# A change to a kernel

A Trainium2 kernel in Tile. Each change is traced through the code before it is run; then its result is given, and at the end why.

## The inputs

From the reference program:

~~~python
D_MODEL = 1024
BATCH = 1
SEQ = 256
DEPTH = 1
HEAD_DIM = 64
BRANCH_WIDTH = D_MODEL // 2
N_BRANCHES = 4
N_HEADS = BRANCH_WIDTH // HEAD_DIM
SSM_HEADS = N_HEADS
SSM_GROUPS = 2
SSM_STATE = 128
SSM_CONV = 4
SSM_CHUNK = 256
SSM_BC = SSM_GROUPS * SSM_STATE
SSM_CONV_DIM = BRANCH_WIDTH + 2 * SSM_BC
MOBA_BLOCK = 256
MOBA_TOPK = 3
MOBA_Q_CHUNK = 64
FOX_Q_BLOCK = 128
SWA_WINDOW = 128
SWA_KV_HEADS = 2
REL_BUCKETS = 32
REL_MAX_EXACT = REL_BUCKETS // 2
REL_MAX_DISTANCE = 1024
N_BIAS_HEADS = 2 * N_HEADS
D_FF = 256 * math.ceil(8 * D_MODEL / 3 / 256)
NORM_EPS = 1e-6
SPLIT_SIZES = (
    BRANCH_WIDTH,
    SSM_CONV_DIM,
    SSM_HEADS,
    3 * BRANCH_WIDTH,
    3 * BRANCH_WIDTH,
    N_HEADS,
    BRANCH_WIDTH,
    2 * SWA_KV_HEADS * HEAD_DIM,
    N_BRANCHES * D_MODEL,
)
D_IN_PROJ = sum(SPLIT_SIZES)
SPLIT_POINTS = [int(v) for v in np.cumsum(SPLIT_SIZES)[:-1]]
DEPTH_2 = 2
N_MIXERS = 2
HG_HEADS = 8
HG_DK = D_MODEL // HG_HEADS
HG_CHUNK = 64
def setup_inputs(seed=0):
    out = dict(first_inputs(seed))
    for name, value in second_inputs(seed + 1).items():
        if name != "x":
            out[name + "_2"] = value
    return out
def setup_inputs(seed=0):
    import zlib
    import numpy as np
    out = dict(_drawn_inputs(seed))
    spreads = {}
    factors = {'conv_b': 3.041,
     'sinks': 2.7,
     'norm_mix_2': 2.747,
     'norm_ffn_2': 3.103,
     'norm_final_2': 8.113,
     'hgrn_lb_2': 7.265,
     'hgrn_norm_2': 4.163,
     'lru_conv_b_2': 8.106,
     'lru_ba_2': 64.0,
     'lru_bx_2': 60.647}
    for name, (base, spread) in spreads.items():
        noise = np.random.default_rng([zlib.crc32(name.encode()), seed]).standard_normal(out[name].shape)
        drawn = base * np.exp(spread * noise) if base else spread * noise
        out[name] = jnp.asarray(drawn.astype(out[name].dtype))
    for name, factor in factors.items():
        out[name] = (out[name] * factor).astype(out[name].dtype)
    return out
~~~

## The kernel

This version passes the check below. Parts that the changes do not touch are left out, as marked.

~~~python
from contextlib import ExitStack
import numpy as np
import concourse.bass as bass
import concourse.tile as tile
from concourse import mybir
from concourse.masks import make_identity
F32 = mybir.dt.float32
F32R = mybir.dt.float32r
I32 = mybir.dt.int32
AF = mybir.ActivationFunctionType
ALU = mybir.AluOpType
AX = mybir.AxisListType
P = 128
D = 1024
S = 256
FF = 2816
EPS = 1e-6
NEG = -1.0e30
NV = 383
BUCKET_START = list(range(17)) + [21, 27, 35, 46, 59, 77, 99, 128, 166, 216]
def bucket_onehot():
    m = np.zeros((33, 2, NV), np.float32)
    for v in range(NV):
        d = 255 - v
        b = sum(1 for s in BUCKET_START if s <= max(d, 0)) - 1
        for g, lim in enumerate((256, 128)):
            if 0 <= d < lim:
                m[b, g, v] = 1.0
            else:
                m[32, g, v] = 1.0
    return m
COLS = [("norm_mix", 8), ("norm_ffn", 8), ("norm_final", 8), ("norm_mix_2", 16), ("norm_ffn_2", 16), ("conv_w", 32),
# ... lines 33 to 59 left out
class Build:
    def __init__(self, tc, a):
        self.tc, self.nc, self.a = tc, tc.nc, a
        self.uid = 0
        self.turn = 0
        self.share = 0
        self.parts = 2
    def nm(self, s):
        self.uid += 1
        return f"{s}_{self.uid}"
    def acc(self):
        return self.ps_acc.tile([P, 512], F32, tag="acc", name=self.nm("acc"))
    def tp(self):
        return self.ps_tp.tile([P, 512], F32, tag="tp", name=self.nm("tp"))
    def split(self, hi, lo, src, eng=None):
        self.nc.scalar.copy(hi, src)
        (eng or self.nc.vector).tensor_tensor(lo, src, hi.bitcast(F32), op=ALU.subtract)
    def split_scaled(self, hi, lo, src, col):
        self.nc.scalar.activation(hi, src, AF.Copy, scale=col)
        self.nc.vector.scalar_tensor_tensor(lo, src, col, hi.bitcast(F32), op0=ALU.mult, op1=ALU.subtract)
    def weights(self, dmas, nk, ncols):
        nc = self.nc
        raw = self.wraw.tile([P, 2048], F32, tag="raw", name=self.nm("raw"))
# ... lines 83 to 85 left out
        step = max(1, min(nk, 1024 // ncols))
        for k0 in range(0, nk, step):
            n = min(step, nk - k0)
            hi = self.wspl.tile([P, 1024], F32R, tag="whi", name=self.nm("whi"))
            lo = self.wspl.tile([P, 1024], F32R, tag="wlo", name=self.nm("wlo"))
# ... lines 91 to 95 left out
    def split_engine(self):
        self.turn += 1
        return self.nc.gpsimd if self.share and self.turn % self.share == 0 else self.nc.vector
    def wunit(self, w, k0, nk, c0, ncols):
        src = w[k0 * P:(k0 + nk) * P, c0:c0 + ncols].rearrange("(k p) c -> p k c", p=P)
        n = self.parts
        self.parts = 1
        def load(r3):
            for i in range(n):
                ks = slice(i * nk // n, (i + 1) * nk // n)
                self.nc.sync.dma_start(r3[:, ks], src[:, ks])
        return self.weights(load, nk, ncols)
    def mm3(self, ps, sh, sl, mh, ml, start, stop):
        mm = self.nc.tensor.matmul
        mm(ps, sh, mh, start=start, stop=False)
        mm(ps, sh, ml, start=False, stop=False)
        mm(ps, sl, mh, start=False, stop=stop)
    def gemm_a(self, hk, w, chunks, apart=0):
        K = len(hk)
        ps = [[self.acc() for _ in range(2)] for _ in chunks]
        nk = 2048 // max(c[1] for c in chunks)
        nk = 8 if nk >= 8 else 4
        late = []
        for k0 in range(0, K, nk):
            n = min(nk, K - k0)
            for ci, (c0, ncols) in enumerate(chunks):
                wk = self.wunit(w, k0, n, c0, ncols)
                for t in range(2):
                    for k in range(n):
                        if t and k0 >= K - apart:
                            late.append((ci, k0 + k, ncols, wk[k]))
                        else:
                            self.mm_a(ps[ci][t], t, hk, k0 + k, ncols, wk[k])
        for ci, k, ncols, wk in late:
            self.mm_a(ps[ci][1], 1, hk, k, ncols, wk)
        return ps
    def mm_a(self, ps, t, hk, k, ncols, wk):
        ts = slice(t * P, (t + 1) * P)
        h, l = hk[k]
        self.mm3(ps[:, :ncols], h[:, ts], l[:, ts], *wk, k == 0, k == len(hk) - 1)
    def gemm_b(self, hk, w, c0, nblk):
        wk = self.wunit(w, 0, 8, c0, nblk * P)
        return [self.block_b(hk, wk, slice(b * P, (b + 1) * P)) for b in range(nblk)]
    def block_b(self, hk, wk, cs):
        n, m = len(hk), cs.stop - cs.start
        ps = self.acc()[:m, :S]
        for k in range(n):
            self.mm3(ps, wk[k][0][:, cs], wk[k][1][:, cs], hk[k][0], hk[k][1], k == 0, k == n - 1)
        return ps
    def norm_input(self, x, n, t, wcol, hi, lo, ss):
        nc = self.nc
        xc = x[:, t, n * 512:(n + 1) * 512]
        junk = self.tmp.tile([P, 512], F32, tag="junk", name=self.nm("junk"), bufs=1)
        if ss is not None:
            nc.scalar.activation(junk, xc, AF.Square, accum_out=ss[:, t, n:n + 1])
        ps = self.tp()
        for j in range(4):
            nc.tensor.transpose(ps[:, j * P:(j + 1) * P], xc[:, j * P:(j + 1) * P], self.ident)
        tsc = self.tmp.tile([P, 4, P], F32, tag="tsc", name=self.nm("tsc"))
        nc.vector.tensor_tensor(tsc, ps.rearrange("p (k c) -> p k c", k=4),
                                wcol[:, n * 4:(n + 1) * 4].unsqueeze(2).to_broadcast([P, 4, P]), op=ALU.mult)
        sl = slice(t * P, (t + 1) * P)
        self.split(hi[n][:, :, sl], lo[n][:, :, sl], tsc)
    def new_h(self):
        hi = [self.hp.tile([P, 4, S], F32R, tag=f"hh{n}", name=self.nm("hh")) for n in range(2)]
        lo = [self.hp.tile([P, 4, S], F32R, tag=f"hl{n}", name=self.nm("hl")) for n in range(2)]
        hk = [(hi[n][:, j], lo[n][:, j]) for n in range(2) for j in range(4)]
        return hi, lo, hk
    def stat(self):
        return self.small.tile([P, 2, 2], F32, tag="ss", name=self.nm("ss"))
    def rstd(self, ss, scale=1.0 / D):
        nc = self.nc
        r = self.small.tile([P, 2], F32, tag="rstd", name=self.nm("rstd"))
        nc.vector.tensor_tensor(r, ss[:, :, 0], ss[:, :, 1], op=ALU.add)
        self.rsqrt(r, r, scale)
        return r
    def rsqrt(self, out, sumsq, scale):
        nc = self.nc
        nc.vector.tensor_scalar(out, sumsq, scale, EPS, op0=ALU.mult, op1=ALU.add)
        self.invsqrt(out)
    def invsqrt(self, v):
        self.nc.gpsimd.tensor_tensor(v, v, self.mhalf.to_broadcast(list(v.shape)), op=ALU.pow)
    def row(self, r):
        made = []
        def get():
            if not made:
                made.append(self.make_row(r))
            return made[0]
        return get
    def make_row(self, r):
        nc = self.nc
        ps = self.tp()
        for t in range(2):
            dg = self.tmp.tile([P, P], F32, tag="dg", name=self.nm("dg"))
            nc.vector.tensor_scalar(dg, self.ident, r[:, t:t + 1], None, op0=ALU.mult)
            nc.tensor.matmul(ps[:, t * P:(t + 1) * P], self.ones, dg, start=True, stop=True)
        rr = self.small.tile([P, S], F32, tag="rrow", name=self.nm("rrow"))
        nc.scalar.copy(rr, ps[:, :S])
        return rr
    def to_T(self, src, hi, lo, t, nblk=4, scale=None, c0=0):
        nc = self.nc
        ps = self.tp()
# ... lines 198 to 201 left out
        if scale is None:
            self.split(h, l, p3)
        elif len(scale) == 1:
            self.split_scaled(h, l, p3, scale[0])
        else:
            for j in range(nblk):
                self.split_scaled(h[:, j], l[:, j], p3[:, j], scale[j])
    def constants(self):
        nc, a, c = self.nc, self.a, self.const
        self.ident = c.tile([P, P], F32, name="ident")
        make_identity(nc, self.ident)
        self.mhalf = c.tile([P, 1], F32, name="mhalf")
        nc.vector.memset(self.mhalf, -0.5)
        self.ones = c.tile([P, P], F32, name="ones")
        nc.vector.memset(self.ones, 1.0)
        self.ones_r = c.tile([P, P], F32R, name="ones_r")
        nc.vector.tensor_copy(self.ones_r, self.ones)
        self.cmask = c.tile([P, 3, P], F32, name="cmask")
# ... lines 220 to 224 left out
        pc = c.tile([P, sum(n for _, n in COLS)], F32, name="pcol")
# ... lines 226 to 230 left out
    def bcast_row(self, ap, n, pool, tag):
        t = pool.tile([P, n], F32, tag=tag, name=self.nm(tag))
        self.nc.gpsimd.dma_start(t, bass.AP(ap.tensor, ap.offset, [[0, P], [1, n]]))
        return t
    def swiglu(self, hk, r, wg, g0, wu, u0, wd, x, finish, apart=0):
        nc = self.nc
        with self.tc.tile_pool(name=self.nm("ffn"), bufs=1) as fp:
            ah = fp.tile([P, FF // P, S], F32R, name=self.nm("ah"))
            al = fp.tile([P, FF // P, S], F32R, name=self.nm("al"))
            for c0 in range(0, FF, 512):
                n = min(512, FF - c0)
                psg, psu = self.gemm_pair(hk, wg, g0 + c0, wu, u0 + c0, n, early=c0 == 0)
                for t in range(2):
                    sg = fp.tile([P, 512], F32, tag="sg", name=self.nm("sg"), bufs=3)
                    pr = fp.tile([P, 512], F32, tag="pr", name=self.nm("pr"), bufs=3)
# ... lines 246 to 250 left out
            for n in range(2):
                (ps,) = self.gemm_a(ak, wd, [(n * 512, 512)], apart=apart if n else 0)
                self.residual(x, n, ps, finish)
    def gemm_pair(self, hk, wg, g0, wu, u0, n, early):
        if not early:
            return self.gemm_a(hk, wg, [(g0, n)])[0], self.gemm_a(hk, wu, [(u0, n)])[0]
        ps = [[self.acc() for _ in range(2)] for _ in range(2)]
        for k0 in (0, 4):
            for i, (w, c0) in enumerate(((wg, g0), (wu, u0))):
                wk = self.wunit(w, k0, 4, c0, n)
                for t in range(2):
                    ts = slice(t * P, (t + 1) * P)
                    for k in range(4):
                        h, l = hk[k0 + k]
                        self.mm3(ps[i][t][:, :n], h[:, ts], l[:, ts], *wk[k],
                                 k0 + k == 0, k0 + k == 7)
        return ps
    def residual(self, x, n, ps, finish):
        for t in range(2):
            xc = x[:, t, n * 512:(n + 1) * 512]
            self.nc.vector.tensor_tensor(xc, ps[t], xc, op=ALU.add)
            finish(n, t)
    def mixer(self, hk, r, rr, x, finish):
        nc, a, tc = self.nc, self.a, self.tc
        w_in = a["w_in"][0]
        with tc.tile_pool(name="yT", bufs=3) as ytp, tc.tile_pool(name="att", bufs=1) as at, \
                tc.tile_pool(name="mdram", bufs=1, space=bass.MemoryType.DRAM) as dr:
            yT = []
            def new_yT():
                h = ytp.tile([P, 4, S], F32R, tag="yh", name=self.nm("yh"))
                l = ytp.tile([P, 4, S], F32R, tag="yl", name=self.nm("yl"))
                yT.append([(h[:, j], l[:, j]) for j in range(4)])
                return h, l
            skew = dr.tile([2, 8, P, NV], F32, name="skew")
            def skew_bias():
                oh = at.tile([33, 2, NV], F32, tag="pt", name="oh", bufs=1)
                nc.gpsimd.dma_start(oh, a["onehot"])
                rb = self.col["rel_bias"][0:33]
                for g in range(2):
                    ps = self.tp()
                    nc.tensor.matmul(ps[:8, :NV], rb[:, g * 8:(g + 1) * 8], oh[:, g], start=True, stop=True)
                    rv = at.tile([8, NV], F32, tag="y", name=self.nm("rv"), bufs=1)
                    nc.vector.tensor_copy(rv, ps[:8, :NV])
                    nc.gpsimd.dma_start(skew[g], rv.unsqueeze(1).to_broadcast([8, P, NV]))
            mb = ExitStack()
            mp = mb.enter_context(tc.tile_pool(name="mamba", bufs=1))
            Q = 40
            wk = self.weights(lambda r3: nc.sync.dma_start(r3, a["w_heads"]), 8, Q)
            ps = self.block_b(hk, wk, slice(0, Q))
            hc = self.col["heads"][:Q]
            sm = at.tile([Q, 2], F32, name="sm")
# ... lines 302 to 305 left out
            v, e = (mp.tile([Q, S], F32, tag="mt", name=self.nm("dt"), bufs=2) for _ in range(2))
            w, d = (mp.tile([Q, S], F32, tag="cv", name=self.nm("dt"), bufs=2) for _ in range(2))
            sp, ac = (mp.tile([Q, S], F32, name=f"dt{i}") for i in range(2))
            nc.vector.tensor_tensor(v, ps[:Q], rr()[:Q], op=ALU.mult)
            nc.vector.tensor_scalar(v, v, hc[:, 0:1], sm[:, 0:1], op0=ALU.add, op1=ALU.mult)
            self.softplus(sp, v, e, w, d)
            nc.vector.tensor_scalar(e, sp, sm[:, 1:2], None, op0=ALU.mult)
            nc.vector.tensor_tensor_scan(ac, self.ones[:Q, 0:1].to_broadcast([Q, S]), e, 0.0, op0=ALU.mult, op1=ALU.add)
            acd = dr.tile([Q, S], F32, name="acd")
            nc.gpsimd.dma_start(acd, ac)
            tcol = at.tile([P, 2, 2, Q], F32, name="tcol")
# ... lines 317 to 325 left out
            def rows4(h0):
                rw = mp.tile([P, 4, S], F32, tag="rows", name=self.nm("rows"), bufs=1)
                nc.gpsimd.dma_start(rw, bass.AP(acd.tensor, acd.offset + h0 * S, [[0, P], [S, 4], [1, S]]))
                return rw
            self.mamba(hk, r, rr, w_in, mp, rows4, dtc, acol, new_yT(), skew_bias)
            mb.close()
            def bias4(g, heads):
                t = at.tile([P, 4, 384], F32, tag="bias", name=self.nm("bias"), bufs=1)
                i = 0
                for h0, n in heads:
                    base = skew[g, h0]
                    nc.gpsimd.dma_start(t[:, i:i + n, P:], bass.AP(base.tensor, base.offset + 127,
                                                                [[NV - 1, P], [P * NV, n], [1, S]]))
                    i += n
                return t
            def forget4(gi):
                t = at.tile([P, 4, 384], F32, tag="bias", name=self.nm("bias"), bufs=1)
                nc.gpsimd.dma_start(t[:, :, P:], bass.AP(acd.tensor, acd.offset + (32 + 4 * gi) * S,
                                                       [[0, P], [S, 4], [1, S]]))
                for i in range(4):
                    h = 4 * gi + i
                    nc.scalar.activation(t[:, i, :P], t[:, i, P:2 * P], AF.Identity, scale=-1.0, bias=ccol[:, 0, h:h + 1])
                    nc.scalar.activation(t[:, i, P:], t[:, i, P:], AF.Identity, scale=-1.0, bias=ccol[:, 1, h:h + 1])
                for c0 in (0, 2 * P):
                    nc.gpsimd.affine_select(t[:, :, c0:c0 + P], t[:, :, c0:c0 + P], pattern=[[0, 4], [-1, P]],
                                            compare_op=ALU.is_ge, fill=NEG, base=0, channel_multiplier=1)
                return t
            def load_qkv(c0):
                out = []
                for i in range(2):
                    t = at.tile([P, 4, S], F32, tag="qk", name=self.nm("qk"), bufs=3)
                    for u in range(2):
                        for b, ps in enumerate(self.gemm_b(hk, w_in, c0 + i * 512 + u * 256, 2)):
                            nc.vector.tensor_tensor(t[:, 2 * u + b], ps, rr(), op=ALU.mult)
                    out.append(t)
                v = at.tile([P, 2, 512], F32, tag="v", name=self.nm("v"), bufs=1)
                (ps,) = self.gemm_a(hk, w_in, [(c0 + 1024, 512)])
                for t in range(2):
                    nc.scalar.activation(v[:, t], ps[t], AF.Copy, scale=r[:, t:t + 1])
                return out[0], out[1], v
            qT, kT, v = load_qkv(1544)
            self.attention(at, qT, lambda j: kT[:, j], lambda t, h: v[:, t, h * 64:(h + 1) * 64],
                           lambda gi: bias4(0, [(4 * gi, 4)]), 2 * P, None, False, new_yT())
            gts = {}
            gp = tc.tile_pool(name="gates", bufs=1)
# ... lines 371 to 374 left out
            qT3 = at.tile([P, 4, S], F32, tag="qk", name=self.nm("qk"), bufs=3)
            pq = [self.acc() for _ in range(4)]
            for k0 in (0, 4):
                raw = self.wraw.tile([P, 2048], F32, tag="raw", name=self.nm("raw"))
                nc.sync.dma_start(raw.rearrange("p (k c) -> p k c", k=4),
                                  w_in[k0 * P:(k0 + 4) * P, 4624:5136].rearrange("(k p) c -> p k c", p=P))
                for u in range(2):
                    hi = self.wspl.tile([P, 1024], F32R, tag="whi", name=self.nm("whi"))
                    lo = self.wspl.tile([P, 1024], F32R, tag="wlo", name=self.nm("wlo"))
                    for k in range(2):
                        ks, rs = (slice((o + k) * 512, (o + k + 1) * 512) for o in (0, 2 * u))
                        self.split(*(v[:, ks].rearrange("p (j g c) -> p g j c", j=4, g=2) for v in (hi, lo)),
                                   raw[:, rs].rearrange("p (g j c) -> p g j c", g=2, j=4))
                    for j in range(4):
# ... lines 389 to 391 left out
            for j in range(4):
                nc.vector.tensor_tensor(qT3[:, j], pq[j][:, :S], rr(), op=ALU.mult)
            kd = at.tile([P, S], F32, name="kd")
            for ps in self.gemm_b(hk, w_in, 5136, 1):
                nc.vector.tensor_tensor(kd, ps, rr(), op=ALU.mult)
            dv = at.tile([P, 2, P], F32, name="dv")
            def gate_tile(i):
                if i not in gts:
                    gts[i] = gpool.tile([P, 2, D], F32, tag="gate", name=self.nm("gate"), bufs=3)
                return gts[i]
            def gate_evict(ps, c0, n, skip=0):
                for t in range(2):
                    c = c0
                    while c < c0 + n:
                        i, o = divmod(c, D)
                        m = min(D - o, c0 + n - c)
                        nc.scalar.activation(gate_tile(i)[:, t, o:o + m], ps[t][:, skip + c - c0:skip + c - c0 + m],
                                             AF.Sigmoid, scale=r[:, t:t + 1])
                        c += m
            (ps,) = self.gemm_a(hk, w_in, [(5264, 320)])
# ... lines 412 to 419 left out
            acc = gpool.tile([P, 2, D], F32, name="bacc")
            sh, sl = [], []
            for i in range(4):
# ... lines 423 to 426 left out
                for n in range(2):
                    if i == 3:
                        sh.append(ytp.tile([P, 4, S], F32R, tag="yh", name=self.nm("sh")))
                        sl.append(ytp.tile([P, 4, S], F32R, tag="yl", name=self.nm("sl")))
                    (ps,) = self.gemm_a(yT[i], a["w_branch"][0, i], [(n * 512, 512)])
                    for t in range(2):
# ... lines 433 to 436 left out
                        else:
                            tm = gpool.tile([P, 512], F32, tag="gtm", name=self.nm("gtm"), bufs=1)
# ... lines 439 to 447 left out
    def softplus(self, out, v, e, w, d):
        nc = self.nc
        nc.vector.scalar_tensor_tensor(e, v, -1.0, v, op0=ALU.mult, op1=ALU.min)
        nc.scalar.activation(e, e, AF.Exp)
        nc.vector.tensor_scalar(w, e, 1.0, None, op0=ALU.add)
        nc.scalar.activation(out, w, AF.Ln)
        nc.vector.tensor_scalar(d, w, -1.0, None, op0=ALU.add)
        nc.vector.tensor_tensor(d, e, d, op=ALU.subtract)
        nc.vector.tensor_tensor(out, out, d, op=ALU.add)
        nc.vector.scalar_tensor_tensor(out, v, 0.0, out, op0=ALU.max, op1=ALU.add)
    def conv4(self, out, xin, wcol, bcol):
        nc = self.nc
        nc.vector.tensor_scalar(out, xin[:, 0:S], wcol[0], bcol, op0=ALU.mult, op1=ALU.add)
        for k in range(1, 4):
            nc.vector.scalar_tensor_tensor(out, xin[:, k:k + S], wcol[k], out, op0=ALU.mult, op1=ALU.add)
    def mamba(self, hk, r, rr, w_in, mp, rows4, dtc, acol, yT, then):
        nc, a = self.nc, self.a
        cw, cb = self.col["conv_w"], self.col["conv_b"]
        xsT = mp.tile([P, 4, S], F32, tag="x4", name="xsT")
        bcT = mp.tile([P, 4, S], F32, name="bcT")
        for b in (4, 6, 0, 2):
            for j, ps in enumerate(self.gemm_b(hk, w_in, 512 + b * P, 2)):
                blk = b + j
                xin = mp.tile([P, S + 3], F32, tag="xin", name=self.nm("xin"), bufs=2)
                nc.gpsimd.memset(xin[:, 0:3], 0.0)
                nc.vector.tensor_tensor(xin[:, 3:], ps, rr(), op=ALU.mult)
                cv = mp.tile([P, S], F32, tag="cv", name=self.nm("cv"), bufs=2)
                self.conv4(cv, xin, [cw[:, k * 8 + blk:k * 8 + blk + 1] for k in range(4)], cb[:, blk:blk + 1])
                nc.scalar.activation(bcT[:, blk - 4] if blk >= 4 else xsT[:, blk], cv, AF.Silu)
        then()
        cbm = []
        for g in range(2):
# ... lines 480 to 483 left out
            c = mp.tile([P, 384], F32, tag="cbm", name=self.nm("cbm"), bufs=2)
            nc.vector.tensor_tensor(c, ps[:, :384], self.cmask.rearrange("p a b -> p (a b)"), op=ALU.mult)
            cbm.append(c)
        xs = mp.tile([P, 2, 512], F32, name="xs")
        xc = mp.tile([P, 2, 512], F32, name="xc")
# ... lines 489 to 496 left out
        zs = mp.tile([P, 2, 512], F32, tag="x4", name="zs")
# ... lines 498 to 500 left out
        for h in range(8):
            if h % 4 == 0:
                rw = rows4(h)
            R = rw[:, h % 4]
            m = mp.tile([P, 384], F32, tag="mt", name=self.nm("mt"), bufs=2)
# ... lines 506 to 508 left out
            nc.vector.tensor_tensor(m, m, cbm[h // 4], op=ALU.mult)
            hs = slice(h * 64, (h + 1) * 64)
            nc.tensor.matmul(y0[:, hs], m[:, 0:P], xc[:, 0, hs], start=True, stop=True)
            nc.tensor.matmul(y1[:, hs], m[:, P:2 * P], xc[:, 0, hs], start=True, stop=False)
            nc.tensor.matmul(y1[:, hs], m[:, 2 * P:], xc[:, 1, hs], start=False, stop=True)
        dsk = self.col["d_skip"]
        ssa = self.small.tile([P, 2], F32, tag="ssa", name="ssa")
        ra = self.small.tile([P, 2], F32, tag="ra", name="ra")
        for t, y in enumerate((y0, y1)):
# ... lines 518 to 520 left out
            nc.vector.tensor_tensor(xs[:, t], xs[:, t], zs[:, t], op=ALU.mult)
            nc.scalar.activation(xc[:, t], xs[:, t], AF.Square, accum_out=ssa[:, t:t + 1])
            nw = self.col["ssm_norm_w"]
            self.to_T(xs[:, t], yT[0], yT[1], t, 4, scale=[nw[:, j:j + 1] for j in range(4)])
        self.rsqrt(ra, ssa, 1.0 / 512)
        self.rstd_a = [ra[:, t:t + 1] for t in range(2)]
    def attention(self, at, qT, kT, v, bias, own0, sinks, split_heads, yT):
        nc = self.nc
        y = at.tile([P, 2, 512], F32, tag="y", name=self.nm("y"), bufs=1)
        for gi in range(2):
            bt = bias(gi)
            sp = at.tile([P, 4, 384], F32, tag="sp", name=self.nm("sp"), bufs=2)
            if split_heads:
                sel = lambda par: slice(2 * par, 2 * par + 2)
                idx = lambda par, jj: 2 * par + jj
                head = lambda i: 4 * (i // 2) + 2 * gi + i % 2
            else:
                sel = lambda par: slice(par, 4, 2)
                idx = lambda par, jj: 2 * jj + par
                head = lambda i: 4 * gi + i
            mx = self.small.tile([P, 2, 4], F32, tag="mx", name=self.nm("mx"))
            sm = self.small.tile([P, 2, 4], F32, tag="sm", name=self.nm("sm"))
            for qt in range(2):
                W = P * (qt + 1)
                o = P * qt
                ps = [self.tp() for _ in range(2)]
                for jj in range(2):
                    for par in range(2):
                        pr = slice(64 * par, 64 * par + 64)
                        nc.tensor.matmul(ps[par][:, jj * W:(jj + 1) * W], qT[pr, 2 * gi + jj, qt * P:(qt + 1) * P],
                                         kT(2 * gi + jj)[pr, :W], start=True, stop=True)
                for par in range(2):
                    b = bt[:, sel(par), P:] if qt else bt[:, sel(par), own0:own0 + P]
                    nc.vector.scalar_tensor_tensor(sp[:, sel(par), o:o + W],
                                                   ps[par][:, :2 * W].rearrange("p (j c) -> p j c", j=2), 0.125, b,
                                                   op0=ALU.mult, op1=ALU.add)
                nc.vector.tensor_reduce(mx[:, qt], sp[:, :, o:o + W], axis=AX.X, op=ALU.max)
            if sinks is not None:
# ... lines 559 to 562 left out
                es = self.small.tile([P, 2, 4], F32, tag="es", name=self.nm("es"))
# ... lines 564 to 566 left out
            for qt in range(2):
                o, W = P * qt, P * (qt + 1)
                for i in range(4):
                    nc.scalar.activation(sp[:, i, o:o + W], sp[:, i, o:o + W], AF.Exp, bias=mx[:, qt, i:i + 1],
                                         accum_out=sm[:, qt, i:i + 1])
            if sinks is not None:
                nc.vector.tensor_tensor(sm, sm, es, op=ALU.add)
            nc.vector.reciprocal(sm, sm)
            pt = at.tile([P, 3, 4, P], F32, tag="pt", name=self.nm("pt"), bufs=1)
# ... lines 576 to 581 left out
            for i in range(4):
                c0, c1 = (slice(qt * 256 + i * 64, qt * 256 + i * 64 + 64) for qt in range(2))
                h = head(i)
                nc.tensor.matmul(po[:, c0], pt[:, 0, i], v(0, h), start=True, stop=True)
                nc.tensor.matmul(po[:, c1], pt[:, 1, i], v(0, h), start=True, stop=False)
                nc.tensor.matmul(po[:, c1], pt[:, 2, i], v(1, h), start=False, stop=True)
            for qt in range(2):
                src = po[:, qt * 256:(qt + 1) * 256]
                if split_heads:
                    src = src.rearrange("p (a b d) -> p a b d", a=2, b=2)
                    dst = y[:, qt].rearrange("p (a b d) -> p a b d", a=2, b=4)[:, :, 2 * gi:2 * gi + 2]
                    f = sm[:, qt].rearrange("p (a b) -> p a b", a=2).unsqueeze(3).to_broadcast([P, 2, 2, 64])
                else:
                    src = src.rearrange("p (a d) -> p a d", a=4)
                    dst = y[:, qt, gi * 256:(gi + 1) * 256].rearrange("p (a d) -> p a d", a=4)
                    f = sm[:, qt].unsqueeze(2).to_broadcast([P, 4, 64])
                nc.vector.tensor_tensor(dst, src, f, op=ALU.mult)
        for t in range(2):
            self.to_T(y[:, t], yT[0], yT[1], t)
    def hgrn(self, hk, r, rr, x, finish):
        nc, a, tc = self.nc, self.a, self.tc
        w = a["hgrn_w_in_2"][0]
        LV = (64, 32, 16, 8, 4, 2, 1)
        with tc.tile_pool(name="hgrn", bufs=1) as hp:
            lbp = self.col["hgrn_lb_2"]
            lb = hp.tile([P, 8], F32, name="lb")
            om = hp.tile([P, 8], F32, name="om")
            lt = hp.tile([P, 2, 8], F32, name="lt")
# ... lines 610 to 618 left out
            for L in LV:
                nb = 64 // L
                m = hp.tile([P, nb, L], F32, name=f"mask{L}")
# ... lines 622 to 627 left out
            v = hp.tile([P, 2, D], F32, name="hv")
            gs = hp.tile([P, 2, D], F32, name="hg")
            oh = [hp.tile([P, 4, S], F32R, name=f"oh{g}") for g in range(2)]
            ol = [hp.tile([P, 4, S], F32R, name=f"ol{g}") for g in range(2)]
            qkf = []
            for g in range(2):
                q, k, f = (hp.tile([P, 4, S], F32, tag=n, name=self.nm(n), bufs=2) for n in ("hq", "hk", "hf"))
                qkf.append((q, k, f))
                for c in range(2):
                    h0 = 4 * g + 2 * c
                    for i, ps in enumerate(self.gemm_b(hk, w, h0 * P, 2)):
                        u = hp.tile([P, S], F32, tag="u", name=self.nm("u"), bufs=3)
                        nc.vector.tensor_tensor(u, ps, rr(), op=ALU.mult)
                        sg = hp.tile([P, S], F32, tag="sgq", name=self.nm("sgq"), bufs=2)
                        nc.scalar.activation(sg, u, AF.Sigmoid)
                        nc.gpsimd.tensor_tensor(q[:, 2 * c + i], u, sg, op=ALU.mult)
                    for i, ps in enumerate(self.gemm_b(hk, w, D + h0 * P, 2)):
                        h = h0 + i
                        u = hp.tile([P, S], F32, tag="u", name=self.nm("u"), bufs=3)
                        nc.vector.tensor_tensor(u, ps, rr(), op=ALU.mult)
                        fj, kj = f[:, 2 * c + i], k[:, 2 * c + i]
                        nc.scalar.activation(fj, u, AF.Sigmoid)
                        nc.scalar.activation(kj, u, AF.Sigmoid, scale=-1.0)
                        nc.vector.tensor_scalar(fj, fj, om[:, h:h + 1], lb[:, h:h + 1], op0=ALU.mult, op1=ALU.add)
                        nc.vector.tensor_scalar(kj, kj, om[:, h:h + 1], None, op0=ALU.mult)
# ... lines 653 to 657 left out
            for g in range(2):
                self.hgrn_v(hp, hk, w, r, v, gs, g)
                self.hgrn_out(hp, g, *sts[g], v, gs, oh[g], ol[g])
            ok = [(oh[g][:, j], ol[g][:, j]) for g in range(2) for j in range(4)]
            ps = self.gemm_a(ok, a["hgrn_w_out_2"][0], [(0, 512), (512, 512)])
            for n in range(2):
                self.residual(x, n, ps[n], finish)
    def hgrn_v(self, hp, hk, w, r, v, gs, g):
        nc = self.nc
        (ps,) = self.gemm_a(hk, w, [(2 * D + g * 512, 512)])
        for t in range(2):
            nc.scalar.activation(v[:, t, g * 512:(g + 1) * 512], ps[t], AF.Copy, scale=r[:, t:t + 1])
        (ps,) = self.gemm_a(hk, w, [(3 * D + g * 512, 512)])
        for t in range(2):
            o = gs[:, t, g * 512:(g + 1) * 512]
            nc.scalar.activation(o, ps[t], AF.Sigmoid, scale=r[:, t:t + 1])
            nc.vector.scalar_tensor_tensor(o, ps[t], r[:, t:t + 1], o, op0=ALU.mult, op1=ALU.mult)
    def hgrn_scores(self, hp, q, k, f, masks, LV):
        nc = self.nc
        st = hp.tile([P, 4, 2, P], F32, tag="st", name=self.nm("st"), bufs=2)
        pr = hp.tile([P, 4 * S], F32, tag="pr", name=self.nm("pr"))
        ph = hp.tile([P, 4 * S], F32R, tag="ph", name=self.nm("ph"))
        pl = hp.tile([P, 4 * S], F32R, tag="pl", name=self.nm("pl"))
# ... lines 681 to 683 left out
        for i in range(2):
            ps = self.tp()
            cs = slice(i * 512, (i + 1) * 512)
            nc.tensor.matmul(ps, self.ones_r, ph[:, cs], start=True, stop=False)
            nc.tensor.matmul(ps, self.ones_r, pl[:, cs], start=False, stop=True)
# ... lines 689 to 692 left out
        G = f.rearrange("p h (n u) -> p (h n) u", u=2)
        for L in LV[::-1]:
            def halves(t):
                return t.rearrange("p h (n u l) -> p (h n) u l", u=2, l=L)
            n, nb = 512 // L, 64 // L
            ps = self.tp()
            for h in range(4):
                for t in range(2):
                    c = (h * 2 + t) * 64
                    ts = slice(t * P, (t + 1) * P)
                    nc.tensor.matmul(ps[:, c:c + 64], k[:, h, ts],
                                     q[:, h, ts].rearrange("p (n u l) -> p n u l", u=2, l=L)[:, :, 1],
# ... lines 705 to 711 left out
            if L < 64:
                G2 = hp.tile([P, n], F32, tag=f"G{L}", name=self.nm("G"), bufs=2)
                nc.vector.tensor_tensor(G2, G[:, :, 0], G[:, :, 1], op=ALU.mult)
                G = G2.rearrange("p (n u) -> p n u", u=2)
            yield None
        ps = self.tp()
        for h in range(4):
            nc.tensor.matmul(ps[:, h * P:(h + 1) * P], k[:, h, :P], q[:, h, P:], start=True, stop=True)
        sx = hp.tile([P, 4, P], F32, tag="sx", name=self.nm("sx"), bufs=2)
        nc.scalar.copy(sx.rearrange("p h c -> p (h c)"), ps)
        yield st, sx
    def hgrn_out(self, hp, g, st, sx, v, gs, oh, ol):
        nc = self.nc
        for t in range(2):
            po = self.tp()
            for h in range(4):
                hs = slice(h * P, (h + 1) * P)
                vs = slice((4 * g + h) * P, (4 * g + h + 1) * P)
                if t:
                    nc.tensor.matmul(po[:, hs], sx[:, h], v[:, 0, vs], start=True, stop=False)
                nc.tensor.matmul(po[:, hs], st[:, h, t], v[:, t, vs], start=t == 0, stop=True)
            so = self.small.tile([P, 4], F32, tag="so", name=self.nm("so"))
            junk = self.tmp.tile([P, 512], F32, tag="junk", name=self.nm("junk"), bufs=1)
            for h in range(4):
                hs = slice(h * P, (h + 1) * P)
                nc.scalar.activation(junk[:, hs], po[:, hs], AF.Square, accum_out=so[:, h:h + 1])
            self.rsqrt(so, so, 1.0 / P)
            on = hp.tile([P, 512], F32, tag="on", name=self.nm("on"), bufs=2)
            nc.vector.tensor_tensor(on.rearrange("p (h c) -> p h c", h=4), po.rearrange("p (h c) -> p h c", h=4),
                                    so.unsqueeze(2).to_broadcast([P, 4, P]), op=ALU.mult)
            nc.vector.tensor_tensor(on, on, gs[:, t, g * 512:(g + 1) * 512], op=ALU.mult)
            self.to_T(on, oh, ol, t, 4, scale=[self.col["hgrn_norm_2"]])
    def lru(self, hk, r, rr, x, finish):
        nc, a, tc = self.nc, self.a, self.tc
        w = a["lru_w_in_2"][0]
        with tc.tile_pool(name="lru", bufs=1) as lp:
            cw, cb = self.col["lru_conv_w_2"], self.col["lru_conv_b_2"]
            ba, bx = self.col["lru_ba_2"], self.col["lru_bx_2"]
            nl, e, wv, d, c8 = (lp.tile([P, 8], F32, name=f"lam{i}") for i in range(5))
            nc.vector.tensor_scalar(nl, self.col["lru_lambda_2"], -1.0, None, op0=ALU.mult)
            self.softplus(c8, nl, e, wv, d)
            nc.vector.tensor_scalar(c8, c8, 8.0, None, op0=ALU.mult)
            hs = lp.tile([P, 8, S], F32, name="hs")
            yg = lp.tile([P, 8, S], F32, name="yg")
            oh = [lp.tile([P, 4, S], F32R, name=f"loh{g}") for g in range(2)]
            ol = [lp.tile([P, 4, S], F32R, name=f"lol{g}") for g in range(2)]
            uc = [lp.tile([P, 4, S], F32, name=f"uc{g}") for g in range(2)]
            rg, ig, av = ([lp.tile([P, 4, S], F32, tag=nm, name=self.nm(nm), bufs=1 + (nm != "av")) for g in range(2)]
                          for nm in ("rg", "ig", "av"))
            def conv(n):
                g, m = divmod(n, 2)
                for i, ps in enumerate(self.gemm_b(hk, w, D + n * 256, 2)):
                    b = 2 * n + i
                    xin = lp.tile([P, S + 3], F32, tag="xin", name=self.nm("xin"), bufs=4)
                    nc.gpsimd.memset(xin[:, 0:3], 0.0)
                    nc.vector.tensor_tensor(xin[:, 3:], ps, rr(), op=ALU.mult)
                    self.conv4(uc[g][:, 2 * m + i], xin, [cw[:, k * 8 + b:k * 8 + b + 1] for k in range(4)],
                               cb[:, b:b + 1])
                uh = lp.tile([P, 2, S], F32R, tag="uh", name=self.nm("uh"), bufs=3)
                ul = lp.tile([P, 2, S], F32R, tag="ul", name=self.nm("ul"), bufs=3)
                self.split(uh, ul, uc[g][:, 2 * m:2 * m + 2])
                return [(uh[:, i], ul[:, i]) for i in range(2)]
            def gate(n, uk):
                g, m = divmod(n, 2)
                def load(r3):
                    for i, nm in enumerate(("lru_wa_2", "lru_wx_2")):
                        nc.sync.dma_start(r3[:, 2 * i:2 * i + 2], a[nm][0, n].rearrange("(k p) c -> p k c", p=P))
                wk = self.weights(load, 4, 256)
                for i in range(2):
                    b = 2 * n + i
                    cs = slice(i * P, (i + 1) * P)
                    for dst, k0, bias in ((rg[g], 0, ba), (ig[g], 2, bx)):
                        ps = self.block_b(uk, wk[k0:k0 + 2], cs)
                        nc.scalar.activation(dst[:, 2 * m + i], ps, AF.Sigmoid, bias=bias[:, b:b + 1])
            def scan(g):
                th = rg[g]
                nc.vector.tensor_tensor(th, th, c8[:, 4 * g:4 * g + 4].unsqueeze(2).to_broadcast([P, 4, S]), op=ALU.mult)
                sq = lp.tile([P, 4, S], F32, tag="sq", name=self.nm("sq"))
                nc.scalar.activation(av[g], th, AF.Exp, scale=-1.0)
                nc.scalar.activation(th, th, AF.Tanh)
                nc.scalar.activation(sq, av[g], AF.Square)
                nc.vector.scalar_tensor_tensor(th, sq, 1.0, th, op0=ALU.add, op1=ALU.mult)
                nc.scalar.activation(th, th, AF.Sqrt)
                nc.gpsimd.tensor_tensor(ig[g], ig[g], uc[g], op=ALU.mult)
                nc.vector.tensor_tensor(ig[g], ig[g], th, op=ALU.mult)
                for i in range(4):
                    nc.vector.tensor_tensor_scan(hs[:, 4 * g + i], av[g][:, i], ig[g][:, i], 0.0, op0=ALU.mult, op1=ALU.add)
            def out(n):
                for i, ps in enumerate(self.gemm_b(hk, w, n * 256, 2)):
                    b = 2 * n + i
                    nc.vector.tensor_tensor(yg[:, b], ps, rr(), op=ALU.mult)
                    nc.scalar.activation(yg[:, b], yg[:, b], AF.Gelu_apprx_tanh)
            def merge(g):
                for n in range(2):
                    bs, gs = slice(4 * g + 2 * n, 4 * g + 2 * n + 2), slice(2 * n, 2 * n + 2)
                    nc.vector.tensor_tensor(yg[:, bs], hs[:, bs], yg[:, bs], op=ALU.mult)
                    self.split(oh[g][:, gs], ol[g][:, gs], yg[:, bs])
            uk = {}
            for step, n in [('conv', 0), ('out', 0), ('conv', 1), ('conv', 2), ('gate', 0), ('conv', 3), ('gate', 1), ('scan', 0), ('gate', 2), ('gate', 3), ('scan', 1), ('out', 1), ('out', 2), ('merge', 0), ('out', 3), ('merge', 1)]:
                if step == "conv":
                    uk[n] = conv(n)
                elif step == "gate":
                    gate(n, uk[n])
                else:
                    {"out": out, "scan": scan, "merge": merge}[step](n)
            ok = [(oh[g][:, j], ol[g][:, j]) for g in range(2) for j in range(4)]
            ps = self.gemm_a(ok, a["lru_w_out_2"][0], [(0, 512), (512, 512)])
            for n in range(2):
                self.residual(x, n, ps[n], finish)
    def body(self):
        nc, a, tc = self.nc, self.a, self.tc
        with ExitStack() as es:
            en = es.enter_context
            self.const = en(tc.tile_pool(name="const", bufs=1))
            self.xp = en(tc.tile_pool(name="xp", bufs=1))
            self.hp = en(tc.tile_pool(name="hp", bufs=1))
            self.small = en(tc.tile_pool(name="small", bufs=2))
            self.tmp = en(tc.tile_pool(name="tmp", bufs=2))
            self.wraw = en(tc.tile_pool(name="wraw", bufs=4))
            self.wspl = en(tc.tile_pool(name="wspl", bufs=4))
            self.ps_acc = en(tc.tile_pool(name="psacc", bufs=4, space=bass.MemoryType.PSUM))
            self.ps_tp = en(tc.tile_pool(name="pstp", bufs=4, space=bass.MemoryType.PSUM))
            x = self.xp.tile([P, 2, D], F32, name="x")
            for n in range(2):
                for t in range(2):
                    nc.sync.dma_start(x[:, t, n * 512:(n + 1) * 512], a["x"][0, t * P:(t + 1) * P, n * 512:(n + 1) * 512])
            self.constants()
            col = self.col
            state = {}
            def begin(wcol):
                state["ss"] = self.stat()
                state["hi"], state["lo"], state["hk"] = self.new_h()
                state["w"] = wcol
            def finish(n, t):
                self.norm_input(x, n, t, state["w"], state["hi"], state["lo"], state["ss"])
# ... lines 847 to 850 left out
            r = self.rstd(state["ss"])
            rr = self.row(r)
            hk = state["hk"]
            begin(col["norm_ffn"])
            self.share = 0
            self.mixer(hk, r, rr, x, finish)
            self.share = 0
            r, hk = self.rstd(state["ss"]), state["hk"]
            wc = self.const.tile([P, 8], F32, name="wc")
# ... lines 860 to 862 left out
            wf = self.bcast_row(a["norm_final"], D, wfs.enter_context(tc.tile_pool(name="wf1", bufs=1)), "wf")
            ss2 = self.stat()
            def finish_block(n, t):
                finish(n, t)
                xc = x[:, t, n * 512:(n + 1) * 512]
                nc.vector.tensor_tensor(xc, xc, wf[:, n * 512:(n + 1) * 512], op=ALU.mult)
                junk = self.tmp.tile([P, 512], F32, tag="junk", name=self.nm("junk"), bufs=1)
                nc.scalar.activation(junk, xc, AF.Square, accum_out=ss2[:, t, n:n + 1])
            self.swiglu(hk, r, a["w_ffn_gate"][0], 0, a["w_ffn_up"][0], 0, a["w_ffn_down"][0], x, finish_block)
            wfs.close()
            hk = state["hk"]
            rf = self.small.tile([P, 2], F32, tag="rf", name="rf")
            r = self.small.tile([P, 2], F32, tag="rstd", name=self.nm("rstd"))
            nc.vector.tensor_tensor(rf, state["ss"][:, :, 0], state["ss"][:, :, 1], op=ALU.add)
            nc.vector.tensor_scalar(rf, rf, 1.0 / D, EPS, op0=ALU.mult, op1=ALU.add)
            r2 = self.small.tile([P, 2], F32, tag="rf2", name="rf2")
# ... lines 879 to 884 left out
            self.invsqrt(rf)
            rr = self.row(r)
            for t in range(2):
                nc.gpsimd.tensor_scalar(x[:, t], x[:, t], rf[:, t:t + 1], None, op0=ALU.mult)
            begin(col["norm_ffn_2"][:, 0:8])
            self.share = 0
            self.hgrn(hk, r, rr, x, finish)
            self.share = 0
            r, hk = self.rstd(state["ss"]), state["hk"]
            begin(col["norm_mix_2"][:, 8:16])
            self.swiglu(hk, r, a["ffn_w_in_2"][0], 0, a["ffn_w_in_2"][0], FF, a["ffn_w_out_2"][0], x, finish)
            r, hk = self.rstd(state["ss"]), state["hk"]
            rr = self.row(r)
            begin(col["norm_ffn_2"][:, 8:16])
            self.share = 2
            self.lru(hk, r, rr, x, finish)
            self.share = 0
            r, hk = self.rstd(state["ss"]), state["hk"]
            ss = self.stat()
            wf = self.bcast_row(a["norm_final_2"], D, en(tc.tile_pool(name="wf2", bufs=1)), "wf")
            def last(n, t):
                xc = x[:, t, n * 512:(n + 1) * 512]
                junk = self.tmp.tile([P, 512], F32, tag="junk", name=self.nm("junk"), bufs=1)
                nc.scalar.activation(junk, xc, AF.Square, accum_out=ss[:, t, n:n + 1])
                nc.vector.tensor_tensor(xc, xc, wf[:, n * 512:(n + 1) * 512], op=ALU.mult)
                if n == 1:
                    r = self.small.tile([P, 1], F32, tag="rlast", name=self.nm("rlast"))
                    nc.vector.tensor_tensor(r, ss[:, t, 0:1], ss[:, t, 1:2], op=ALU.add)
                    self.rsqrt(r, r, 1.0 / D)
                    for i in range(2):
                        xh = x[:, t, i * 512:(i + 1) * 512]
                        if i:
                            nc.scalar.activation(xh, xh, AF.Copy, scale=r)
                        else:
                            nc.vector.tensor_scalar(xh, xh, r, None, op0=ALU.mult)
                        eng = nc.scalar if i else nc.sync
                        eng.dma_start(a["out"][0, t * P:(t + 1) * P, i * 512:(i + 1) * 512], xh)
            self.swiglu(hk, r, a["ffn_w_in_2"][1], 0, a["ffn_w_in_2"][1], FF, a["ffn_w_out_2"][1], x, last, apart=6)
_INS = ["x", "w_in", "w_branch", "w_out", "w_ffn_gate", "w_ffn_up", "w_ffn_down", "norm_final", "norm_final_2",
        "hgrn_w_in_2", "hgrn_w_out_2", "lru_w_in_2", "lru_wa_2", "lru_wx_2", "lru_w_out_2", "ffn_w_in_2", "ffn_w_out_2"]
def kernel(**inputs):
# ... lines 926 to 929 left out
    for name, arr in pack(inputs).items():
        arrays[f"in_{name}_dram"] = arr
        args[name] = nc.dram_tensor(f"in_{name}_dram", arr.shape, mybir.dt.from_np(arr.dtype), kind="ExternalInput").ap()
    args["out"] = nc.dram_tensor("out_0_dram", (1, S, D), F32, kind="ExternalOutput").ap()
    with tile.TileContext(nc, schedule_with_timeline_sim=True) as tc:
        Build(tc, args).body()
    r = _run(nc, [arrays], core_ids=[0])
    return r.results[0]["out_0_dram"]
~~~

## The check

Each version is built for the chip and then run in the instruction-level simulator with its race detector on. The run must end, and the outputs must be finite and agree with the reference within bounds. A version can fail by a data race, a semaphore race, a deadlock, NaN or inf, wrong values, a read of memory that it has not written, or a refusal by the build. The simulator fills memory that was never written with NaN and refuses most reads of bytes that still belong to an earlier tile. Tile gives a tile its slot at its first write; tiles of one tag take their slots in the order in which the code first writes them, while other ready work may be reordered; a deadlock over slots is found when the kernel is built.

## Change 1, to the kernel above

~~~diff
--- before.py
+++ after.py
@@ -756,7 +756,7 @@
             oh = [lp.tile([P, 4, S], F32R, name=f"loh{g}") for g in range(2)]
             ol = [lp.tile([P, 4, S], F32R, name=f"lol{g}") for g in range(2)]
             uc = [lp.tile([P, 4, S], F32, name=f"uc{g}") for g in range(2)]
-            rg, ig, av = ([lp.tile([P, 4, S], F32, tag=nm, name=self.nm(nm), bufs=1 + (nm != "av")) for g in range(2)]
+            rg, ig, av = ([lp.tile([P, 4, S], F32, tag=nm, name=self.nm(nm), bufs=2) for g in range(2)]
                           for nm in ("rg", "ig", "av"))
             def conv(n):
                 g, m = divmod(n, 2)
@@ -782,38 +782,62 @@
                     cs = slice(i * P, (i + 1) * P)
                     for dst, k0, bias in ((rg[g], 0, ba), (ig[g], 2, bx)):
                         ps = self.block_b(uk, wk[k0:k0 + 2], cs)
-                        nc.scalar.activation(dst[:, 2 * m + i], ps, AF.Sigmoid, bias=bias[:, b:b + 1])
-            def scan(g):
+                        last = nc.scalar.activation(dst[:, 2 * m + i], ps, AF.Sigmoid, bias=bias[:, b:b + 1])
+                return last.ins
+            def decay(g):
                 th = rg[g]
                 nc.vector.tensor_tensor(th, th, c8[:, 4 * g:4 * g + 4].unsqueeze(2).to_broadcast([P, 4, S]), op=ALU.mult)
                 sq = lp.tile([P, 4, S], F32, tag="sq", name=self.nm("sq"))
                 nc.scalar.activation(av[g], th, AF.Exp, scale=-1.0)
-                nc.scalar.activation(th, th, AF.Tanh)
-                nc.scalar.activation(sq, av[g], AF.Square)
+                last = nc.scalar.activation(th, th, AF.Tanh)
+                nc.vector.tensor_tensor(sq, av[g], av[g], op=ALU.mult)
                 nc.vector.scalar_tensor_tensor(th, sq, 1.0, th, op0=ALU.add, op1=ALU.mult)
-                nc.scalar.activation(th, th, AF.Sqrt)
                 nc.gpsimd.tensor_tensor(ig[g], ig[g], uc[g], op=ALU.mult)
-                nc.vector.tensor_tensor(ig[g], ig[g], th, op=ALU.mult)
+                return last.ins
+            def scan(g):
+                last = nc.scalar.activation(rg[g], rg[g], AF.Sqrt)
+                nc.vector.tensor_tensor(ig[g], ig[g], rg[g], op=ALU.mult)
                 for i in range(4):
                     nc.vector.tensor_tensor_scan(hs[:, 4 * g + i], av[g][:, i], ig[g][:, i], 0.0, op0=ALU.mult, op1=ALU.add)
+                return last.ins
             def out(n):
                 for i, ps in enumerate(self.gemm_b(hk, w, n * 256, 2)):
-                    b = 2 * n + i
-                    nc.vector.tensor_tensor(yg[:, b], ps, rr(), op=ALU.mult)
-                    nc.scalar.activation(yg[:, b], yg[:, b], AF.Gelu_apprx_tanh)
-            def merge(g):
-                for n in range(2):
-                    bs, gs = slice(4 * g + 2 * n, 4 * g + 2 * n + 2), slice(2 * n, 2 * n + 2)
-                    nc.vector.tensor_tensor(yg[:, bs], hs[:, bs], yg[:, bs], op=ALU.mult)
-                    self.split(oh[g][:, gs], ol[g][:, gs], yg[:, bs])
+                    nc.vector.tensor_tensor(yg[:, 2 * n + i], ps, rr(), op=ALU.mult)
+            def gelu(n):
+                bs = slice(2 * n, 2 * n + 2)
+                nc.scalar.activation(yg[:, bs], yg[:, bs], AF.Gelu_apprx_tanh)
+            def merge(n):
+                g, bs, gs = n // 2, slice(2 * n, 2 * n + 2), slice(2 * (n % 2), 2 * (n % 2) + 2)
+                nc.vector.tensor_tensor(yg[:, bs], hs[:, bs], yg[:, bs], op=ALU.mult)
+                self.split(oh[g][:, gs], ol[g][:, gs], yg[:, bs])
             uk = {}
-            for step, n in [('conv', 0), ('out', 0), ('conv', 1), ('conv', 2), ('gate', 0), ('conv', 3), ('gate', 1), ('scan', 0), ('gate', 2), ('gate', 3), ('scan', 1), ('out', 1), ('out', 2), ('merge', 0), ('out', 3), ('merge', 1)]:
-                if step == "conv":
-                    uk[n] = conv(n)
-                elif step == "gate":
-                    gate(n, uk[n])
-                else:
-                    {"out": out, "scan": scan, "merge": merge}[step](n)
+            uk[0] = conv(0)
+            out(0)
+            gelu(0)
+            for n in (1, 2):
+                uk[n] = conv(n)
+            gate(0, uk[0])
+            uk[3] = conv(3)
+            for n in (1, 2, 3):
+                last = gate(n, uk[n])
+            out(1)
+            with tc.issue_after(last):
+                decay(0)
+                last = decay(1)
+            out(2)
+            with tc.issue_after(last):
+                scan(0)
+                last = scan(1)
+            with tc.issue_after(last):
+                gelu(1)
+            merge(0)
+            merge(1)
+            out(3)
+            with tc.issue_after(last):
+                gelu(2)
+                gelu(3)
+            merge(2)
+            merge(3)
             ok = [(oh[g][:, j], ol[g][:, j]) for g in range(2) for j in range(4)]
             ps = self.gemm_a(ok, a["lru_w_out_2"][0], [(0, 512), (512, 512)])
             for n in range(2):
~~~

### Trace

1. Hunks in order.
 - Tile line: `av` goes from bufs 1 to bufs 2; `rg` and `ig` keep 2.
 - `gate`: keeps the handle of its last Sigmoid and returns `last.ins`.
 - Old `scan` becomes `decay` (c8 product, Exp, Tanh, square, combine, ig*uc) and `scan` (Sqrt, product, four scans). The square moves from ScalarE to VectorE. Both return a ScalarE instruction.
 - `out` loses the Gelu; the new `gelu(n)` covers two blocks of `yg`. `merge` takes a pair index 0..3.
 - The step list becomes straight code with four `tc.issue_after(last)` blocks.

2. Is there space for the second `av`? One tile is 4*256*4 = 4096 B.
 - lru pool: lam 160, hs 8192, yg 8192, oh and ol 16384, uc 8192, rg, ig and av 8192 each, xin about 4224, uh 6144, ul 6144, sq 4096. That is about 86.3 KB.
 - The mixer runs over the same outer pools. Its yT pool takes 24576 B. Its att pool takes bias 6144, qk 12288, v 4096, y 4096, pt 6144 and sp 12288. Its gates take 24576 + 8192 + 2048 B. That is already over 104 KB in the printed tiles.
 - The lru phase stays below a phase that already fits, even after growing. Space closes.

3. Does `av` have enough slots for the new order? `decay(0)` writes `av[0]`, `decay(1)` writes `av[1]`, and only then does `scan(0)` read `av[0][:, i]`. With one slot, `av[1]` would wait for a release behind `scan(0)`, whose Sqrt is placed behind `decay(1)`: a cycle. The line `bufs=2` gives each its own slot, so that cycle does not exist. `rg` and `ig` have two tiles in two slots.

4. `sq` has one slot (pool default) and two tiles. `decay(0)` writes it with `tensor_tensor(sq, av[g], av[g])` and reads it in the `scalar_tensor_tensor`. `decay(1)` writes the next one. `scan` does not touch `sq`, so the release depends only on work inside `decay(0)`. No wait leads back.

5. The `uh`/`ul` ring has 3 slots. First writes: conv 0, 1, 2, then conv 3, which needs slot 0. `gate(0, uk[0])` is emitted before `conv(3)` and is the last reader of `uk[0]`. Its matmuls write `acc` tiles evicted by Sigmoids that lie outside every `issue_after` block. Gates 1, 2 and 3 then read `uk[1]`, `uk[2]` and `uk[3]`, all assigned by then. Closed.

6. Weight and PSUM rings. The conv and out steps load one raw tile and two whi/wlo pairs (step = 1024//256 = 4 of 8). Each gate loads one raw tile and one pair.
 - Their hi copies run on ScalarE through `split`. Do the new edges hold any of these back? `out(1)`, `out(2)` and `out(3)` stand outside the with blocks, and so do all merges, so their copies carry no added edge.
 - The `acc` tiles of `out` are evicted by the VectorE product into `yg`, with no Gelu behind them needed for release.
 - Within the blocks, ScalarE instructions are only Exp, Tanh, Sqrt and Gelu. None reads PSUM or a ring shared with weights. No slot cycle.

7. Are the issue edges themselves acyclic? `issue_after` adds a NoSync edge from each traced ScalarE instruction to the given one.
 - First: `last` = the final Sigmoid of gate 3; the block traces Exp and Tanh of both groups.
 - Second: `last` = the Tanh of `decay(1)`; the block traces two Sqrts.
 - Third and fourth: `last` = the Sqrt of `scan(1)`, before Gelu 1 and then Gelu 2 and 3.
 
 Each target is traced earlier than its followers. Rebinding `last` inside a block does not alter the object already passed to the context manager. Every target is a `nc.scalar` call, so it lies on the engine that the edge governs. The form `.ins` on the result is not printed elsewhere, leaving a small builder risk.

8. Could a NoSync edge stand in for a needed semaphore? Take `scan(1)`: Sqrt reads `rg[1]`, last written by the VectorE combine, which itself reads the Tanh output. That cross-engine dependency is on the combine, not on the Tanh named in the edge, so it keeps its sync and orders Tanh transitively. Exp in `decay(g)` reads `rg[g]` after the VectorE c8 product, which depends on the Sigmoids. Gelu 1 reads `yg[:, 2:4]` from the `out(1)` products and shares no bytes with the Sqrt. No race is found.

9. `decay` values. th = r*c8; av = exp(-th); th = tanh(th); sq = av*av = exp(-2 th0); (sq+1)*tanh(th0) = 1 - exp(-2 th0). Then `scan` takes the root and multiplies it into ig*uc. This is the old formula. Tanh overwrites th after Exp has read it, a write-after-read on one tile that Tile tracks. The GpSimd product on `ig[g]` is SBUF only; its result is read by the VectorE product in `scan`, a tracked cross-engine dependency.

10. New operand legality. The square on VectorE has both inputs on the same fp32 SBUF tile, starting at partition 0, so both start in one quadrant. Gelu takes `yg[:, 2n:2n+2]`, 512 fp32 elements in SBUF, in place elementwise. The change adds no ScalarE function to lru, so no new table set is needed.

11. Coverage of `yg`. `out(n)` writes blocks 2n and 2n+1 for n = 0, 1, 2, 3. Gelu runs once each: 0 early, 1 after the scans, 2 and 3 last. Order in code:
 - `gelu(0)` after `out(0)`;
 - `gelu(1)` after `out(1)` and before `merge(1)`;
 - `gelu(2)`, `gelu(3)` after `out(2)` and `out(3)`, before their merges.
 
 No merge reads a raw gate.

12. Merge indices. n=0: g 0, bs 0:2, gs 0:2. n=1: g 0, bs 2:4, gs 2:4. n=2: g 1, bs 4:6, gs 0:2. n=3: g 1, bs 6:8, gs 2:4. Old `merge(g)` covered the same pairs. `hs[:, 0:4]` comes from `scan(0)` and `hs[:, 4:8]` from `scan(1)`, both traced before `merge(0)`. Each `oh`/`ol` half is fully written before `gemm_a(ok, ...)`.

13. Every gate result exists before `decay`: gate 0 and 1 fill `rg[0]`/`ig[0]` blocks 0..3, gates 2 and 3 fill group 1, with `2 * m + i` reaching 3. `uc[g]` is complete after conv 3.

14. Weighing. No certain fault follows from any step. The riskiest new access is the late read of `av[0]` in `scan(0)` after `av[1]` is written; `bufs=2` closes it. What remains is the unseen behaviour of `.ins` and of the scheduler under the added edges, whose targets all lie earlier. The forecast is that the version passes.

Verdict before the run: it passes the check (chance of passing: 91 in 100).

### Result

The version passed the check.

## Why change 1 passed

A near version deadlocked:

~~~text
DeadlockException: Deadlock detected!
Tile av_1304_7611 (needed by I-8223, InstActivation from kernel.py::791) is waiting for a slot of tag 'av' of pool 'lru' (bufs=1); all of that tag's slots are held by av_1303_7610.
Tile whi_1426_8453 (needed by I-8455, InstTensorCopy from kernel.py::75) is waiting for a slot of tag 'whi' of pool 'wspl' (bufs=4); all of that tag's slots are held by whi_1416_8385, whi_1418_8389, whi_1421_8419, whi_1423_8423.
Tile raw_1467_8655 (needed by I-8656, InstDMACopy from kernel.py::106) is waiting for a slot of tag 'raw' of pool 'wraw' (bufs=4); all of that tag's slots are held by raw_1425_8451, raw_1430_8485, raw_1457_8587, raw_1462_8621.
[cut]
~~~

From that version to this one:

~~~diff
--- before.py
+++ after.py
@@ -757,5 +757,5 @@
             ol = [lp.tile([P, 4, S], F32R, name=f"lol{g}") for g in range(2)]
             uc = [lp.tile([P, 4, S], F32, name=f"uc{g}") for g in range(2)]
-            rg, ig, av = ([lp.tile([P, 4, S], F32, tag=nm, name=self.nm(nm), bufs=1 + (nm != "av")) for g in range(2)]
+            rg, ig, av = ([lp.tile([P, 4, S], F32, tag=nm, name=self.nm(nm), bufs=2) for g in range(2)]
                           for nm in ("rg", "ig", "av"))
             def conv(n):
@@ -791,5 +791,5 @@
                 nc.scalar.activation(av[g], th, AF.Exp, scale=-1.0)
                 last = nc.scalar.activation(th, th, AF.Tanh)
-                nc.scalar.activation(sq, av[g], AF.Square)
+                nc.vector.tensor_tensor(sq, av[g], av[g], op=ALU.mult)
                 nc.vector.scalar_tensor_tensor(th, sq, 1.0, th, op0=ALU.add, op1=ALU.mult)
                 nc.gpsimd.tensor_tensor(ig[g], ig[g], uc[g], op=ALU.mult)
~~~

`decay(1)` writes `av[1]` with its Exp before `scan(0)` has read `av[0]` in `tensor_tensor_scan(hs[:, 4 * g + i], av[g][:, i], ...)`. Both tiles are therefore live together, and `bufs=2` on the `rg, ig, av` line gives each its own slot.

With `bufs=1 + (nm != "av")` the near version has one `av` slot. The message names an activation as needing the second `av` tile while the first holds the only slot; that fits the Exp of `decay(1)`. The cycle follows from the code:
- The slot comes free only after the scans of `scan(0)`.
- Those scans read `ig[0]`, whose product reads the Sqrt output.
- `with tc.issue_after(last)` puts that Sqrt behind the Tanh of `decay(1)`.
- That Tanh overwrites `th`, which the waiting Exp must read first.

The `whi` and `raw` waits are likely consequences: later weight loads queue behind work that cannot finish.

The deciding rule, from the message and the Tile slot rule, is that a tile takes its slot at its first write and, when all of the tag's slots are held, waits until a holder is released. The kernel before the change ran with one slot because its old `scan(0)` read `av[0]` to the end before `scan(1)` wrote `av[1]`. Moving the square to VectorE does not touch this cycle; that edit alone is not run.

The trace in hindsight. Step 3 decided it: it names the one-slot cycle through the Sqrt placed behind `decay(1)`, and the near version's message shows that wait. Recounted: the lru pool sums to 86304 B, with each `xin` tile of 1036 B padded to 1056 B, and the mixer tiles listed in step 2 to 104448 B. Step 7 left `.ins` open, and step 14 left open both `.ins` and the scheduler's handling of the added edges; the pass settles that the build takes them without a deadlock. The pass also agrees with steps 4 to 6, which found no slot cycle over `sq`, `uh`/`ul` and the weight rings. Chip behaviour is not run.

To carry over. When one loop body is split into two phases run for all groups in turn, count the tiles of each tag that live across the split, and check that `bufs` covers them, above all where `issue_after` edges put the releasing work behind the next group's first write.
